# A change to a kernel

A Trainium2 kernel in raw Bass. Each change is traced through the code before it is run; then its result is given, and at the end why.

## The inputs

From the reference program:

~~~python
D_MODEL = 1024
BATCH = 1
SEQ = 256
DEPTH = 1
HEAD_DIM = 64
MIX_WIDTH = D_MODEL
A_WIDTH = MIX_WIDTH // 2
B_WIDTH = MIX_WIDTH - A_WIDTH
A_HEADS = A_WIDTH // HEAD_DIM
B_HEADS = B_WIDTH // (2 * HEAD_DIM)
DIL_PATTERNS = ((128, 1), (512, 4), (2048, 16))
BAND_BLOCK = 128
Q_BLOCK = 128
N_EXPERTS = 32
TOP_K = 4
D_FF = D_MODEL
SWIGLU_LIMIT = 7.0
SWIGLU_ALPHA = 1.702
MOE_BLOCK = 128
RMS_EPS = 1e-6
ATTN_SCALE = HEAD_DIM ** -0.5
IN_SIZES = (A_WIDTH, A_WIDTH, A_WIDTH, B_WIDTH, B_WIDTH, B_WIDTH)
IN_WIDTH = sum(IN_SIZES)
IN_SPLITS = tuple(int(v) for v in np.cumsum(IN_SIZES)[:-1])
DEPTH_2 = 2
GRID_W = 64
CTX_LEN = 256
N_Q_HEADS = 8
N_KV_HEADS = 2
GQA_GROUP = N_Q_HEADS // N_KV_HEADS
HEAD_DIM_2 = 128
ATTN_WIDTH = N_Q_HEADS * HEAD_DIM_2
KV_WIDTH = N_KV_HEADS * HEAD_DIM_2
ROPE_THETA = 10000.0
ROPE_FREQS = HEAD_DIM_2 // 4
ATTN_SCALE_2 = 1.0 / math.sqrt(HEAD_DIM_2)
GMLP_WIDTH = D_MODEL
GMLP_GROUPS = 4
GMLP_GROUP_DIM = GMLP_WIDTH // GMLP_GROUPS
def setup_inputs(seed=0):
    out = dict(first_inputs(seed))
    for name, value in second_inputs(seed + 1).items():
        if name != "x":
            out[name + "_2"] = value
    return out
def setup_inputs(seed=0):
    import zlib
    import numpy as np
    out = dict(_drawn_inputs(seed))
    spreads = {}
    factors = {'norm1_g': 2.817,
     'a_q_norm_g': 8.0,
     'a_k_norm_g': 8.0,
     'b_q_norm_g': 5.135,
     'b_k_norm_g': 4.755,
     'lambda_q1': 8.0,
     'lambda_q2': 2.914,
     'diff_norm_g': 4.555,
     'b_router': 4.59,
     'b_gate_up': 8.0,
     'b_down': 8.0,
     'ctx_2': 3.116,
     'q_norm_g_2': 8.0,
     'k_norm_g_2': 8.0,
     'conv_b_2': 7.909,
     'conv_norm_b_2': 8.0}
    for name, (base, spread) in spreads.items():
        noise = np.random.default_rng([zlib.crc32(name.encode()), seed]).standard_normal(out[name].shape)
        drawn = base * np.exp(spread * noise) if base else spread * noise
        out[name] = jnp.asarray(drawn.astype(out[name].dtype))
    for name, factor in factors.items():
        out[name] = (out[name] * factor).astype(out[name].dtype)
    return out
~~~

## The kernel

This version passes the check below. Parts that the changes do not touch are left out, as marked.

~~~python
from contextlib import ExitStack, contextmanager
import numpy as np
import concourse.bass as bass
from concourse import mybir
F32 = mybir.dt.float32
I32 = mybir.dt.int32
U32 = mybir.dt.uint32
ALU = mybir.AluOpType
ACT = mybir.ActivationFunctionType
AX = mybir.AxisListType.X
P = 128
D = 1024
KD = D // P
SEQ = 256
# ... lines 15 to 17 left out
NE, TOPK = 32, 4
# ... lines 19 to 25 left out
CPE = 12
# ... lines 27 to 32 left out
TAPS = 31
PADT = TAPS // 2
SEGW = SEQ + 2 * PADT
# ... lines 36 to 49 left out
HEAVY = ([("cg", k) for k in range(KD)] + [("qkv", i) for i in range(6)] + [("gu", i) for i in range(4)]
# ... lines 51 to 56 left out
def _place():
# ... lines 58 to 60 left out
    after = {("cg", 0): [("h", 3)], ("gu", 0): [("turn", 5)], ("qkv", 4): [("turn", 0)], ("qkv", 5): [("turn", 2)],
# ... lines 62 to 79 left out
        w = PLACES[w]
        now = 10 * e + MOMENT[w]
        ready = lambda s: all(done.get(d, now) <= now - (14 if s == ("mu",) else 2) for d in after.get(s, []))
        if w in "AB":
            slots = 2 * (NBLK - START) - 1
            quota = -(-(2 * (e - START) + (w == "B")) * len(HEAVY) // (slots + 2))
            if heavy and ready(heavy[0]) and len(HEAVY) - len(heavy) < quota:
                place[e, w] = heavy.pop(0)
                done[place[e, w]] = now
        else:
            for s in light:
                if ready(s):
                    light.remove(s)
                    place[e, w] = s
                    done[s] = now
                    break
    assert not heavy and not light, (heavy, light)
    return place
# ... lines 98 to 103 stand in the diff
    def put(name, n, dram=None):
        nonlocal c, d
        CH[name] = c
        c += n
        if dram is None:
            DRAM[name] = d
            d += n
        else:
            DRAM[name] = dram
    put("w_in", 12)
    put("pair", 2 * PAIRG)
    put("w_out", 4)
    put("pair2", 2 * PAIRL)
    CH["moe"] = c
    DRAM["moe"] = d
    d += NE * CPE
    CX = d
    d += len(HEAVY)
    for e in range(NBLK):
        for ci in range(CPE):
# ... lines 124 to 130 stand in the diff
                put(("cx", PLACE[e, w]), 1, CX + HEAVY.index(PLACE[e, w]))
    CH["after_moe"] = c
    DRAM["after_moe"] = d
    for l in range(LAYERS):
        put(("cg", l), 8)
        put(("gu", l), 4)
        put(("gv", l), 4)
        for br in ("gmlp", "attn", "conv"):
            if br == "attn":
                put(("qkv", l), 6)
            for n in range(2):
                put(("gate", br, l, n), 2)
                put(("out", br, l, n), 2)
        put(("w_out", l), 4)
        for h in range(2):
            put(("ff1", l, h), 8)
            put(("ff2", l, h), 8)
    CH["total"] = c
    DRAM["total"] = d
_plan()
COL = {}
def _cols():
    c = 0
    def put(name, n):
        nonlocal c
        COL[name] = c
        c += n
    put("cond", 24)
    put("b_ada", 48)
    put("norm1", 8)
    put("norm2", 8)
    put("qk_a", 2)
    put("qk_b", 2)
    put("diff", 1)
    for l in range(LAYERS):
        for n, w in (("ada_b", 48), ("mix_pre", 8), ("mix_post", 8), ("gmlp_norm", 8), ("conv_b", 8),
                     ("conv_g", 8), ("conv_nb", 8), ("ffn_pre", 8), ("ffn_post", 8), ("conv_w", TAPS * 8)):
            put((n, l), w)
# ... lines 169 to 172 left out
def _cst():
    c = 0
    for name, n in (("ident", 128), ("ones", 128), ("tri", 128), ("iota", 2 * CAP), ("iotae", NE), ("index", 1), ("lane", 1), ("fold", 32), ("pairsel", 2), ("cos", 128),
# ... lines 176 to 182 left out
class Signals:
    def __init__(self, nc, ctx, known, per):
        self.nc, self.ctx, self.known, self.per = nc, ctx, known, per
        self.sems, self.count, self.marks, self.newper = {}, {}, {}, {}
        self.tag, self.i, self.prefix, self.asked = None, None, "", -1
    def sem(self, name):
        if name not in self.sems:
            self.sems[name] = self.ctx.enter_context(self.nc.semaphore(name))
        return self.sems[name]
    def mark(self, name, *keys, inc=1):
        name = self.prefix + name
        self.count[name] = self.count.get(name, 0) + inc
        for key in keys:
            assert (self.prefix, key) not in self.marks, key
            self.marks[self.prefix, key] = (name, self.count[name], self.tag)
        return self.sem(name), inc
    def at(self, key, lag=0):
        found = self.known.get((self.prefix, key)) or self.known.get(("", key))
        if found is None:
            assert not self.known, key
            return self.sem("unknown"), 1
        name, v, tag = found
        step, trips = self.per.get((tag, name), (0, 1))
        if tag is not None and tag == self.tag:
            v -= lag * step
            assert v >= 1, (key, v)
            return self.sem(name), self.i * step + v
        return self.sem(name), v + step * (trips - 1)
    def last(self, name):
        name = self.prefix + name
        if self.tag is None:
            return self.sem(name), self.count[name]
        return self.sem(name), self.i * self.per.get((self.tag, name), (1, 1))[0] + self.count[name]
    @contextmanager
    def loop(self, eng, tag, trips):
        start = dict(self.count)
        self.tag = self.prefix + tag
# ... lines 220 to 228 left out
def build(nc, args, known, per):
    stream, mods_d, mods2_d, cols_d, rows_d, cst_d, x_d, ctx_d, ws_d, wr_d, bd_d, bgu_d, out_d = args
    with ExitStack() as ctx:
        def sb(name, shape, dt=F32):
            return ctx.enter_context(nc.sbuf_tensor(name, shape, dt))
# ... lines 234 to 238 left out
        x = sb("x", [P, TT, D])
        mod = sb("mod", [P, 48])
        modb = sb("modb", [P, 2, 48])
        aff = sb("aff", [P, 8, KD])
        cond = sb("cond", [P, 24])
        stats = sb("stats", [P, NSTAT])
        area = sb("area", [P, AREA])
        flag = sb("flag", [P, 2], I32)
        idx = sb("idx", [P, TT + 1, 8], U32)
        row_at = sb("row_at", [P, TT * TOPK], U32)
        slot_at = sb("slot_at", [P, 2], U32)
        ps = ctx.enter_context(nc.psum_tensor("ps", [P, 8, 512], F32))
        rows_h = nc.dram_tensor("input_rows", (2 * SEQ, 512), F32).ap()
        rows_y = nc.dram_tensor("expert_rows", (STORED * CAP, D), F32).ap()
        K = Signals(nc, ctx, known, per)
        mark, at, last = K.mark, K.at, K.last
        landed = [K.sem(f"weights_landed{s}") for s in range(RING)]
        inputs_stored = K.sem("input_rows_stored")
        inputs_came = [K.sem(f"input_rows_came{s}") for s in range(2)]
# ... lines 258 to 263 stand in the diff
        def v(off, *shape):
            n = int(np.prod(shape))
            assert off + n <= AREA, (off, n)
            ap = area[:, off:off + n]
            if len(shape) == 2:
                ap = ap.rearrange("p (a b) -> p a b", a=shape[0])
            if len(shape) == 3:
                ap = ap.rearrange("p (a b c) -> p a b c", a=shape[0], b=shape[1])
            return ap
        stat_at = {}
        stat_n = [0]
        def stat(key, n=1):
            if isinstance(key, tuple) and key[-1] in ("ms", "rt", "rstd"):
                key = key[:-1] + ("ssq",)
            if key not in stat_at:
                stat_at[key] = stat_n[0]
                stat_n[0] += n
                assert stat_n[0] <= NSTAT, stat_n
            return stats[:, stat_at[key]:stat_at[key] + n]
# ... lines 283 to 287 left out
        B1 = 2048
# ... lines 289 to 321 left out
        pick = v(B1 + 13269, TT, NE)
        gpick = v(B1 + 13333, TT, NE)
        eqb = v(B1 + 13397, TT, NE)
        gateT = v(B1 + 13461, SEQ)
        counts = v(B1 + 13717, NE)
        most = v(B1 + 13749, 8)
        came = [v(at_, D) for at_ in (25088, 26112, 18880, 19904)]
        gate2h = v(20928, 512)
        at_row = v(22704, TT, TOPK, NE)
        at_slot = v(22960, TT, TOPK)
        kept = v(22968, TT, TOPK)
        dgy = v(B1 + 2048, KD, P)
        gate2b = v(B1 + 3072, D)
        wr = v(23808, KD, NE)
        bdn = v(24064, D)
        mods = v(25088, 2, KD * MODW)
        def sums_at(e):
            return [m // MODG for m, at_ in enumerate(MOD_AT) if at_ is not None and at_ in ((e - 1, 1), (e, 0)) and m % MODG == MODG - 1]
# ... lines 340 to 350 stand in the diff
        def landing(m):
            n = m - LATE if m < HALF else m - HALF
            return (middle_landed if m < HALF else later_landed)[m % 2], 16 * (1 + n // 2)
        part2l = con("distB", 2 * MODC * P).rearrange("p (s n) -> p s n", s=2)
        part2lt = con("distB", MODC * P, 2 * MODC * P)
        hTc = v(B1 + 2048, KD, SEQ)
        gvc = v(B1 + 13760, TT, D)
        mergedc = v(B1 + 13760, KD, SEQ)
        glpc = v(18880, KD, SEGW)
        prc = v(21680, 512)
        ptc = v(22192, TT, SEQ)
        rsc = v(21680, SEQ)
        uTc = v(27136, KD, SEQ)
        tqc = v(27136, 4, 512)
        yc = v(27136, TT, D)
        qTc = v(29184, KD, SEQ)
        xnc = v(29184, TT, D)
        dgc = v(29184, KD, P)
# ... lines 369 to 372 left out
        def cvp(m):
            return v(21168 if m == 0 else 18880 + 2 * SEGW * (m - 1), 2, SEQ)
# ... lines 375 to 381 left out
        glp = v(10240, KD, 2, SEGW)
# ... lines 383 to 398 left out
        spill_landed = [K.sem(f"spill_weights_landed{s}") for s in range(RING)]
# ... lines 400 to 410 left out
        def _(pe):
# ... lines 412 to 429 left out
            def chunk(c):
                if c > K.asked:
                    pe.wait_ge(landed[c % RING], 16 * (c // RING + 1))
                    K.asked = c
                return ring[:, c % RING]
            def closed(ins, key, c, last_of_chunk, last_of_group):
                if last_of_chunk:
                    ins.then_inc(*mark("weights_used", ("chunk", c), *([("full", key)] if last_of_group else [])))
                elif last_of_group:
                    ins.then_inc(*mark("product_full", ("full", key)))
            def features(first, kgs, rhs, n, key, j0=0, nb=4, ready=None):
                for j in range(nb):
                    b = claim("acc", (key, j0 + j))
                    for k in range(4 * kgs):
                        if ready and j == 0:
                            pe.wait_ge(*at(ready[k]))
                        w = chunk(first + k // 4)
# ... lines 447 to 449 left out
            def tokens(first, kgs, lhs, tiles, key, ready=None, then=None):
                for t in range(tiles):
                    b = claim("acc", (key, t))
                    for k in range(4 * kgs):
                        if ready and t == 0:
                            pe.wait_ge(*at(ready[k]))
                        w = chunk(first + k // 4)
# ... lines 457 to 460 left out
            def close_sums(key, chunks, b):
                for m, g in enumerate(chunks):
# ... lines 463 to 482 left out
            for g in range(3):
                tokens(CH["w_in"] + 2 * g, 2, lambda k, t: hT1[:, k, t * P:(t + 1) * P], TT, ("proj", g),
# ... lines 485 to 487 left out
            def later_products():
                for g in range(3, 6):
                    for t in range(TT):
                        key = (("proj", g), t)
                        b = claim("side", key)
                        for k in range(KD):
                            c = CH["w_in"] + 2 * g + k // 4
                            w = chunk(c)
# ... lines 496 to 499 left out
            def pair_products():
                for n in range(PAIRG + PAIRL):
                    b = claim("side", ("pair", n))
                    pe.wait_ge(*at("condb"))
                    for k in range(KD):
                        c = (CH["pair"] + 2 * n if n < PAIRG else CH["pair2"] + 2 * (n - PAIRG)) + k // 4
                        w = chunk(c)
# ... lines 507 to 516 left out
            def fold_pair(n):
# ... lines 518 to 523 left out
                for j in range(4):
                    i = mm(ps[:, b, c0 + 2 * j:c0 + 2 * j + 2], pairb[n][:, j * P:(j + 1) * P], con("pairsel", 2), start=True, stop=True)
# ... lines 526 to 572 left out
            for k in range(KD):
                turn(lambda t: o1[:, t, k * P:(k + 1) * P], ("oT", k), TT, ["oA" if k < 4 else "oB"])
            for g in range(2):
                features(CH["w_out"] + 2 * g, 2, lambda k: hT1[:, k, :], SEQ, "mix", 4 * g,
                         ready=None if g else [("drained", ("oT", k)) for k in range(KD)])
# ... lines 578 to 626 left out
            def context_heavy(step, second):
# ... lines 628 to 630 left out
                if step == ("cg", 0):
# ... lines 632 to 636 left out
                n = CH["cx", step]
                w = chunk(n).rearrange("p a (b n) -> p (a b) n", n=SEQ)
# ... lines 639 to 648 left out
                ins.then_inc(*mark("weights_used", ("chunk", n), ("full", key)))
# ... lines 650 to 692 left out
                if kind in ("mu", "var"):
                    pe.wait_ge(*at(("C", "cv") if kind == "mu" else ("C", "cvsq")))
                    for k in range(KD):
                        ins = mm(ps[:, b, 0:SEQ], ones, cvc(k) if kind == "mu" else uTc[:, k, :], start=(k == 0), stop=(k == KD - 1))
                    ins.then_inc(*mark("mixed_full", ("full", key)))
                if kind == "bc":
                    pe.wait_ge(*at(("C", "dg")))
                    for j in range(4):
                        ins = mm(quarter(j), ones, dgc[:, 4 * i + j], start=True, stop=True)
                    ins.then_inc(*mark("spread_full", ("full", key)))
            def context_at(e):
                def work(place):
                    step = PLACE.get((e, place))
                    if place == "A" and e < TT:
                        totals_begin(e)
                    if step and place in "AB":
                        context_heavy(step, place == "B" and e < STORED)
                    elif step:
# ... lines 711 to 716 stand in the diff
                    base = 16 * (2 * NE * (K.spill_pass) + ci // RING + 1)
                    pe.wait_ge(spill_landed[ci % RING], K.i * 32 + base)
                return ring[:, ci % RING]
            def half(h):
                return slice(CAP * h, CAP * h + CAP)
            def project(tag, e, name, bank, first):
                for k in range(KD):
                    w = expert_chunk(e, first + k // 2, k % 2 == 0)
                    for h in range(2):
                        i = mm(ps[half(h), bank, :], xT[:, k % 4, half(k // 4)], w[:, 2 * (k % 2) + h, :],
                               start=False, stop=(k == KD - 1))
                    if k % 2:
                        i.then_inc(*mark("weights_used", (tag, "chunk", first + k // 2), *([(tag, name)] if k == KD - 1 else [])))
            def biases(tag, before):
                pe.wait_ge(*before("row"))
                for n in range(4):
                    r = slice(NE * n, NE * n + NE)
                    i = mm(ps[half(n % 2), (GATE, UP)[n // 2], :], pickrow[r, :], bgu[r, :], start=True, stop=False)
# ... lines 735 to 761 left out
            def expert(tag, e, before, scattered, weighed, upcoming, sums, work):
# ... lines 763 to 805 left out
                    if upcoming:
                        pe.wait_ge(*at((tag, "xT")))
                    for g in sums_at(e):
                        pe.wait_ge(*at(("folded", g)))
                        for r in range(4):
                            i = mm(ps[32 * r:32 * r + 32, TURN, 0:2 * MODG * MODC], con("fold", 32),
                                   folded[:, g % 2, r].rearrange("p f s -> p (f s)"), start=True, stop=True)
                    i.then_inc(*mark("modulation_full", (tag, "sums")))
                pe.wait_ge(*at((tag, "act")))
                for c in range(4):
                    i = nc.tensor.transpose(ps[:, GATE, c * P:(c + 1) * P], actb[:, c * P:(c + 1) * P], ident)
                i.then_inc(*mark("hidden_turned", (tag, "aTr")))
                work("B")
                work("l2")
                pe.wait_ge(*at((tag, "actT")))
                for k in range(KD):
                    w = expert_chunk(e, 8 + k // 2, k % 2 == 0)
                    for h in range(2):
# ... lines 824 to 830 stand in the diff
                    pe.wait_ge(*at((done, "y")))
                    pe.wait_ge(*at((done, "y+", 1) if t == 0 else (("end", tag), "y+", 0)))
                    scatter(("end", tag), t)
            def idle(place):
                pass
            pe.wait_ge(*at("bgu"))
            first = ("first", "moe")
            pe.wait_ge(*at((first, "sel")))
            gather(first)
            for n in range(PAIRG + 2, PAIRG + PAIRL):
                fold_pair(n)
            turn_rows(first)
            pe.wait_ge(*at(("drained", ("pairs", PAIRG))))
            for e in range(NBLK):
                prev = ("moe", e - 1) if e else first
                expert(("moe", e), e, lambda key: at((prev, key)), e > STORED, e >= STORED, e < NE, True, context_at(e))
            ending("moe", ("moe", NE))
            for e in range(NBLK, NBLK + 8):
# ... lines 849 to 852 left out
            with nc.tensor.If(over > 0):
                K.prefix = "spill_"
                for p in range(1, NPASS):
                    tag = f"moe{p}"
                    K.spill_pass = p - 1
                    pe.wait_ge(*at((("end", f"moe{p - 1}" if p > 1 else "moe"), "y+", 1)))
# ... lines 859 to 862 left out
                    with K.loop(pe, tag, NE):
                        expert(tag, None, lambda key: at((tag, key), lag=1), True, True, True, False, idle)
                    ending(tag, tag)
                pe.wait_ge(*at((("end", f"moe{NPASS - 1}"), "y+", 1)))
                K.prefix = ""
            for b in (0, 1, 2, 3, 6, 7):
                users.pop(b, None)
            for l in range(LAYERS):
# ... lines 871 to 882 left out
                for g in range(4):
                    features(CH["cg", l] + 2 * g, 2, hx, N, (L, "cg"), 4 * g,
# ... lines 885 to 887 left out
                for g in range(2):
                    features(CH["gu", l] + 2 * g, 2, hx, N, (L, "gu"), 4 * g)
                for g in range(2):
                    tokens(CH["gv", l] + 2 * g, 2, lambda k, t: hT[:, k, t * P:(t + 1) * P], nt, (L, "gv", g))
# ... lines 892 to 900 left out
                def branch(br, src, ready, between=None, after_gate=None):
                    for g in range(2):
                        if g and between:
                            between()
                        features(CH["gate", br, l, g], 2, hx, N, (L, "gate", br), 4 * g)
                        if g == 0 and after_gate:
                            after_gate()
                        features(CH["out", br, l, g], 2, lambda k: src[:, k, 0:N], N, (L, "out", br), 4 * g,
                                 ready=None if g else ready)
                branch("gmlp", uT, [(L, "usv", f) for f in range(KD)], after_gate=spatial)
                for g in range(3):
                    tokens(CH["qkv", l] + 2 * g, 2, lambda k, t: hT[:, k, t * P:(t + 1) * P],
# ... lines 913 to 929 left out
                def turn_probs(h, seg):
                    nk = 4 if seg == 0 else 2
                    key = (L, h, seg)
                    par = units.index((h, seg)) % 2
                    for t in range(TT):
                        turn(lambda j: tmp[:, 2 * par + t, j * P:(j + 1) * P], (key, "pt", t), nk, [(key, "p", t)])
                def average(h, seg):
# ... lines 937 to 939 left out
                    par = units.index((h, seg)) % 2
# ... lines 941 to 986 left out
                def parts(c, key, halves, between):
                    bs = [claim("acc", (key, j)) for j in range(4)]
                    for n, (lo, hi) in enumerate(halves):
                        between(n)
                        for j in range(4):
                            for k in range(KD):
                                if j == 0:
                                    pe.wait_ge(*at(("drained", ((L, "h2", n), k))))
                                w = chunk(c + k // 4)
# ... lines 996 to 999 left out
                def mixed(t, g):
                    b = claim("acc", ((L, "wo", g), t))
                    for k in range(KD):
                        if t == 0 and g == 0:
                            pe.wait_ge(*at((L, "merged", k)))
                        c = CH["w_out", l] + 2 * g + k // 4
                        i = mm(ps[:, b, :], merged[:, k, t * P:(t + 1) * P], chunk(c)[:, k % 4, :], start=(k == 0), stop=(k == KD - 1))
# ... lines 1007 to 1012 left out
                if l == 0:
                    parts(CH["ff1", l, 0], (L, "ff1", 0), ((SEQ, 2 * SEQ), (0, SEQ)),
                          lambda n: turned_rows((L, "h2", 1), (L, "xn2"), 0, TT) if n else None)
                    later_sums(MODS // MODG - 1, 1)
                else:
                    parts(CH["ff1", l, 0], (L, "ff1", 0), ((0, P), (P, SEQ)),
                          lambda n: turned_rows((L, "h2", n), (L, "xn2"), n, n + 1))
                for hf in range(2):
                    for g in range(4):
                        if g or hf:
                            features(CH["ff1", l, hf] + 2 * g, 2, hf_, nf * P, (L, "ff1", hf), 4 * g)
# ... lines 1024 to 1027 left out
                    for g in range(2):
# ... lines 1029 to 1033 left out
                        tokens(CH["ff2", l, hf] + 4 * g, 4, lambda k, t: hid[:, k, t * P:(t + 1) * P], nf, (L, "ff2", hf, g),
# ... lines 1035 to 1037 left out
        def _(dve):
# ... lines 1039 to 1132 left out
                V.tensor_copy(condb[:, :, 32 * s:32 * s + 32], cond[:, 8 + 8 * s:16 + 8 * s].unsqueeze(2).to_broadcast([P, KD, 32])).then_inc(*mark("vector_steps", *(["condb"] if s else [])))
# ... lines 1134 to 1190 left out
                V.tensor_copy(ov, ps[:, B(key), 0:256].rearrange("p (t d) -> p t d", t=TT)).then_inc(*mark("vector_steps", ("drained", key)))
# ... lines 1192 to 1233 left out
            for k in range(KD):
                dve.wait_ge(*at(("full", ("oT", k))))
                g = col("diff") if k >= 4 else 1.0
                TS(hT1[:, k, :], ps[:, B(("oT", k)), 0:SEQ], g, None, ALU.mult).then_inc(*mark("turned_read", ("drained", ("oT", k))))
# ... lines 1238 to 1259 left out
                V.tensor_copy(idxf[:, t, :], idx[:, t, :]).then_inc(*mark("vector_steps"))
# ... lines 1261 to 1290 left out
                V.tensor_copy(gate[:, 0:NE, t], gpick[:, t, :]).then_inc(*mark("vector_steps"))
# ... lines 1292 to 1297 left out
            def busiest():
# ... lines 1299 to 1302 left out
                V.tensor_copy(flag[:, 1:2], idx[:, TT, 0:1]).then_inc(*mark("vector_steps"))
                V.tensor_copy(stat("top"), idx[:, TT, 0:1]).then_inc(*mark("vector_steps"))
# ... lines 1305 to 1308 left out
                TS(onehot[:, NE:NBLK], con("index", 1), stat("top"), None, ALU.is_equal).then_inc(*mark("vector_steps"))
                TS(eqb[:, 0, :], con("iotae", NE), stat("top"), None, ALU.is_equal).then_inc(*mark("vector_steps"))
# ... lines 1311 to 1316 left out
                    V.tensor_reduce(table[:, NE, :], pick, AX, ALU.add).then_inc(*mark("vector_steps"))
# ... lines 1318 to 1341 left out
            def modulation_parts(at_):
                if at_ in MOD_AT:
                    m = MOD_AT.index(at_)
# ... lines 1345 to 1377 left out
            def context_taps():
                w = lambda k, tap: col(("conv_w", 0), tap * 8 + k)
                for m in range(KD // 2):
                    for tap in range(TAPS):
                        for k in (2 * m, 2 * m + 1):
                            src = glpc[:, k, tap:tap + SEQ]
# ... lines 1384 to 1393 left out
            after_cg = [at_ for at_, step in PLACE.items() if step == ("cg", KD - 1)][0][0]
            def context_fill(e, n):
                if e > after_cg:
                    for _ in range(n):
                        if next(ctaps, 0) == 0:
                            return
            def pairs(a):
                return a.rearrange("p (a q) -> p a q", a=2)
            def context_heavy(step):
                kind, i = step[0], step[-1]
                key = ("C",) + step
                if kind in ("gate", "wo") or step == ("qkv", 1):
                    if step == ("wo", 3):
                        r = rstd_of(("C", "y"), TT, D)
                        dve.wait_ge(*at(("drained", ("C", "bc", 1))))
                        for t in range(TT):
                            STT(yc[:, t, :], yc[:, t, :], r[:, t:t + 1], bcc, ALU.mult, ALU.mult).then_inc(*mark("vector_steps"))
                            dve.wait_ge(*last("vector_steps"))
                            TT_(ctxr[:, t, :], ctxr[:, t, :], yc[:, t, :], ALU.add).then_inc(*mark("x_updated", ("L0", "x1", TT + t)))
# ... lines 1413 to 1418 stand in the diff
                    if i == KD - 1:
                        dve.wait_ge(*last("products_taken"))
                if kind in ("gu", "gv"):
                    if step == ("gu", 0):
                        dve.wait_ge(*at(("full", ("C", "turn", 5))))
                    dve.wait_ge(*at(("sq", key)))
                    TS(tbc, tbc, 0.044715, 1.0, ALU.mult, ALU.add).then_inc(*mark("vector_steps"))
                    dve.wait_ge(*last("vector_steps"))
                    TT_(tbc, tbc, ps[:, b, :], ALU.mult).then_inc(*mark("cubics_ready", ("cub", key)))
                    dve.wait_ge(*at(("gs", key)))
                    dst = uTc[:, 2 * i:2 * i + 2, :] if kind == "gu" else gvc[:, :, SEQ * i:SEQ * i + SEQ]
                    TT_(dst, pairs(tbc), pairs(ps[:, b, :]), ALU.mult).then_inc(*mark("products_taken", ("drained", key)))
                    if step == ("gv", 3):
                        dve.wait_ge(*at(("C", "gvq")))
                        V.tensor_reduce(stat((("C", "gv"), "ssq"), TT), stat(("C", "gvq"), 8).rearrange("p (t i) -> p t i", t=TT), AX, ALU.add).then_inc(*mark("vector_steps", ("ssq", ("C", "gv"))))
                        r = rstd_of(("C", "gv"), TT, D)
                        for t in range(TT):
                            j = TS(gvc[:, t, :], gvc[:, t, :], r[:, t:t + 1], None, ALU.mult)
# ... lines 1437 to 1456 left out
                        dve.wait_ge(*last("vector_steps"))
                        TT_(dst, dst, pairs(tbc), ALU.add).then_inc(*mark("products_taken", ("drained", key), *([("C", "merged")] if step == ("out", "conv", 3) else [])))
                    dve.wait_ge(*last("products_taken"))
                    if step == ("out", "attn", 3):
                        TT_(modb[:, 1, 16:24], mod2[:, 0, 1, 16:24], col(("ada_b", 0), 16, 8), ALU.add).then_inc(*mark("vector_steps"))
                        dve.wait_ge(*last("vector_steps"))
                        TT_(aff[:, 5], modb[:, 1, 16:24], col(("mix_post", 0), 0, 8), ALU.mult).then_inc(*mark("vector_steps"))
                        dve.wait_ge(*last("vector_steps"))
                        for k in range(KD):
                            j = TS(dgc[:, k], ident, aff[:, 5, k:k + 1], None, ALU.mult)
                        j.then_inc(*mark("diagonals", ("C", "dg")))
            def context_light(step):
                kind, i = step[0], step[-1]
                key = ("C",) + step
                if kind in ("turn", "prob", "avg", "bc"):
                    return
                if step == ("h", 0):
                    dve.wait_ge(*last("modulation_read"))
# ... lines 1475 to 1482 stand in the diff
                dve.wait_ge(*at(("full", key)))
                b = B(key)
                if kind == "h":
                    for j in range(2):
                        k = 2 * i + j
                        n = TS(hTc[:, k, :], ps[:, b, j * SEQ:(j + 1) * SEQ], aff[:, 1, k:k + 1], modb[:, 1, k:k + 1], ALU.mult, ALU.add)
                    n.then_inc(*mark("modulated", ("drained", key)))
                if kind == "score":
                    V.tensor_reduce(stat(("C", "nm"), TT), pairs(ps[:, b, :]), AX, ALU.max, negate=True).then_inc(*mark("maxima_ready", ("C", "nm", i)))
                    dve.wait_ge(*at(("drained", key)))
                    V.reciprocal(stat(("C", "rd"), TT), stat(("C", "den"), TT)).then_inc(*mark("vector_steps"))
                    dve.wait_ge(*last("vector_steps"))
                    TT_(pairs(prc), pairs(prc), stat(("C", "rd"), TT).unsqueeze(2).to_broadcast([P, TT, SEQ]), ALU.mult).then_inc(*mark("probs_ready", ("C", "p", i)))
                if kind == "sv":
                    for j in range(2):
                        f = 2 * i + j
                        bs = rows[:, ROW["bs"] + P * i:ROW["bs"] + P * i + P].unsqueeze(1).to_broadcast([P, TT, P])
                        STT(pairs(smc), pairs(ps[:, b, j * SEQ:(j + 1) * SEQ]), col(("gmlp_norm", 0), f), bs, ALU.mult, ALU.add).then_inc(
# ... lines 1501 to 1539 left out
                V.tensor_reduce(at_slot, at_row, AX, ALU.add).then_inc(*mark("vector_steps"))
# ... lines 1541 to 1563 left out
            def expert(tag, e, before, scattered, weighed, upcoming, main, work):
# ... lines 1565 to 1620 left out
                if not upcoming:
# ... lines 1622 to 1625 left out
                    dve.wait_ge(*at((tag, "chunk", CPE - 1)))
# ... lines 1627 to 1641 left out
            first = ("first", "moe")
            choose(first, 0)
            V.tensor_reduce(onehot[:, 0:NE], ident.rearrange("p (r e) -> p e r", e=NE), AX, ALU.add).then_inc(*mark("vector_steps"))
# ... lines 1645 to 1651 left out
            for e in range(NBLK):
                prev = ("moe", e - 1) if e else first
                expert(("moe", e), e, lambda key: at((prev, key)), e > STORED, e >= STORED, e < NE, True, context_at(e))
            for t in range(TT):
                tag = ("end", "moe")
# ... lines 1657 to 1663 left out
            with nc.vector.If(over > 0):
                K.prefix = "spill_"
                V.memset(yacc, 0.0).then_inc(*mark("vector_steps"))
                dve.wait_ge(*last("vector_steps"))
                for p in range(1, NPASS):
                    tag = f"moe{p}"
# ... lines 1670 to 1674 left out
                    dve.wait_ge(*at((("moe", NBLK - 1), "bias")) if p == 1 else last("row_picked"))
                    V.tensor_copy(pickrow, onehot[:, 0:1].to_broadcast([P, CAP])).then_inc(*mark("row_picked", (("first", tag), "row")))
                    dve.wait_ge(*at((("first", tag), "rows")))
                    with K.loop(dve, tag, NE) as e:
# ... lines 1679 to 1684 left out
                K.prefix = ""
# ... lines 1686 to 1712 left out
            for l in range(LAYERS):
# ... lines 1714 to 1724 left out
                V.memset(glp[:, :, :, 0:PADT], 0.0).then_inc(*mark("vector_steps"))
                dve.wait_ge(*last("vector_steps"))
                V.memset(glp[:, :, :, SEQ + PADT:SEGW], 0.0).then_inc(*mark("vector_steps"))
# ... lines 1728 to 1739 left out
                for k in range(KD):
                    ka, kb = ((L, "cg"), 2 * k), ((L, "cg"), 2 * k + 1)
                    dve.wait_ge(*at(("full", ka)))
                    dve.wait_ge(*at(("drained", kb)))
                    TT_(glp[:, k, 0:ns, PADT:PADT + SEQ], segs(ps[:, B(ka), 0:N]), segs(tmp[:, k % 4, 0:N]), ALU.mult).then_inc(*mark("products_taken", ("drained", ka)))
# ... lines 1745 to 2000 left out
        def _(act):
# ... lines 2002 to 2008 left out
            def sumsq(key, tiles, junk, ready=()):
                for r in ready:
                    act.wait_ge(*at(r))
                for t, src in enumerate(tiles):
# ... lines 2013 to 2059 left out
            for h in range(B_HEADS):
# ... lines 2061 to 2073 left out
                A(pairb[h], ps[:, B(("pair", h)), :], ACT.Identity).then_inc(*mark("products_copied", ("drained", ("pair", h))))
# ... lines 2075 to 2079 left out
            def pair_sums(n):
                act.wait_ge(*at(("full", ("pair", n))))
                act.wait_ge(*at(("full", ("pairs", n - 2)) if n > PAIRG + 1 else ("part", MOD1 - 1)))
                A(pairb[n], ps[:, B(("pair", n)), :], ACT.Identity).then_inc(*mark("products_copied", ("drained", ("pair", n))))
# ... lines 2084 to 2108 left out
            def context_heavy(step):
# ... lines 2110 to 2115 left out
                earlier = [p for p in HEAVY[:HEAVY.index(step)] if p[0] not in ("gate", "wo") and p != ("qkv", 1)]
                if earlier and kind != "wo" and step != ("qkv", 1):
                    act.wait_ge(*at(("drained", ("C",) + earlier[-1])))
                if kind == "cg":
# ... lines 2120 to 2200 left out
            def expert(tag, weighed, upcoming, store, work):
# ... lines 2202 to 2222 left out
                act.wait_ge(*at((tag, "chunk", CPE - 1)))
# ... lines 2224 to 2232 left out
            rows_in(("first", "moe"))
            context_squares()
            for e in range(NBLK):
                expert(("moe", e), e >= STORED, e < NE, (e,), context_at(e))
            act.wait_ge(*at("flag"))
            over = nc.scalar.value_load(flag[0:1, 0:1], min_val=0, max_val=1)
            with nc.scalar.If(over > 0):
                K.prefix = "spill_"
                for p in range(1, NPASS):
                    tag = f"moe{p}"
                    A(stat(("primer", tag)), stat(("x1", "rt"), TT)[:, 0:1], ACT.Identity).then_inc(*mark("outputs_ready"))
                    rows_in(("first", tag))
                    with K.loop(act, tag, NE):
                        expert(tag, True, True, None, idle)
                K.prefix = ""
            for l in range(LAYERS):
# ... lines 2249 to 2262 left out
                for k in range(KD):
                    kb = ((L, "cg"), 2 * k + 1)
                    act.wait_ge(*at(("full", kb)))
                    if k >= 4:
                        act.wait_ge(*at(("drained", ((L, "cg"), 2 * k - 8))))
# ... lines 2268 to 2275 left out
                for n in range(len(items) + 1):
                    if n < len(items):
                        key, dst, w_ = items[n]
                        act.wait_ge(*at(("full", key)))
                        act.wait_ge(*at(("drained", items[n - 4][0]) if n >= 4 else ("drained", ((L, "cg"), 8 + 2 * n))))
# ... lines 2281 to 2370 left out
                        act.wait_ge(*at(("full", key)))
                        if j >= 8:
                            act.wait_ge(*at((L, "hid", hf, j - 8)))
                        elif hf:
                            act.wait_ge(*at((L, "hid", 0, j + 8)))
                        A(tmp[:, j % 8, 0:NF], ps[:, B(key), 0:NF], ACT.Relu).then_inc(*mark("relus_ready", ("drained", key)))
                    if hf == 0:
                        spread(1)
                        for g in range(2):
                            for t in range(nf):
                                key = ((L, "ff2", 0, g), t)
                                act.wait_ge(*at(("full", key)))
                                A(yb[:, t, 512 * g:512 * g + 512], ps[:, B(key), :], ACT.Identity).then_inc(*mark("products_copied", ("drained", key)))
                for t in range(nf):
                    sumsq(((L, "y", 1), t), [yb[:, t, :]], junkb, [("drained", ((L, "ff2", 1, 1), t))])
                    if l + 1 < LAYERS:
                        sumsq(((f"L{l + 1}", "n1"), t), rowsx[t:t + 1], junkb, [(L, "x2", t)])
        @block.gpsimd
# ... lines 2389 to 2394 stand in the diff
                if n < NBLK:
                    pool.wait_ge(*at(("found", n)))
                    pool.wait_ge(*at((("moe", n - 3) if n > 2 else ("first", "moe"), "xTr")))
                    nc.gpsimd.indirect_dma_start(xes[n % 2], None, rows_h, bass.IndirectOffsetOnAxis(ap=slot_at[:, n % 2:n % 2 + 1], axis=0)).then_inc(inputs_came[n % 2], 16)
            pool.wait_ge(*at("row_at"))
            pool.wait_ge(rows_stored, 32 * STORED)
            for n in range(TT * TOPK):
                if n >= 4:
                    pool.wait_ge(*at(("taken", n - 4)))
                t, j = n % TT, n // TT
                nc.gpsimd.indirect_dma_start(came[n % 4], None, rows_y, bass.IndirectOffsetOnAxis(ap=row_at[:, TOPK * t + j:TOPK * t + j + 1], axis=0)).then_inc(rows_came[n % 4], 16)
            pool.wait_ge(*at(("L0", "xn", 0)))
            for l in range(LAYERS):
                N = SEQ
                L = f"L{l}"
                def load_sums(m):
                    if m > LATE + 1:
                        pool.wait_ge(*at(("part2", m - 2)))
# ... lines 2413 to 2415 left out
                for br in ("attn", "conv"):
                    for f in range(KD):
# ... lines 2418 to 2421 left out
                        if l == 0 and (br, f) in (("attn", 0), ("conv", 3), ("conv", 4)):
                            load_sums(HALF + 1 + (("attn", 0), ("conv", 3), ("conv", 4)).index((br, f)))
        @block.sync
        def _(sp):
            used = K.sem("weights_used")
            def load(c, slot_, sem):
                sp.dma_start(ring[:, slot_], stream[c].rearrange("p (k n) -> p k n", k=4)).then_inc(sem, 16)
            def one(c, d):
                if c >= RING:
                    sp.wait_ge(used, c - RING + 1)
                load(d, c % RING, landed[c % RING])
# ... lines 2433 to 2435 left out
                sp.dma_start(mods[:, g % 2], mods_d[g]).then_inc(mods_landed[g % 2], 16)
            end, cut = CH["total"], CH["after_moe"]
            for g in range(EARLY):
                load_mod(g)
            for c in range(CH["moe"]):
                one(c, c)
                for g in {6: (6, 7), 7: (8,), 8: (9, 10), 9: (11,), 10: (12,), 11: (13,), 12: (14,), 13: (15,)}.get(c, ()):
                    load_mod(g)
            sp.wait_ge(*at(("part", MOD1 - 1)))
            def context(e, place):
                step = PLACE.get((e, place))
                if step and place in "AB":
                    one(CH["cx", step], DRAM["cx", step])
            for e in range(NBLK):
                if e == NE:
                    sp.wait_ge(*at("flag"))
                    top = nc.sync.value_load(flag[0:1, 1:2], min_val=0, max_val=NE - 1)
                for ci in range(CPE):
# ... lines 2454 to 2460 stand in the diff
            over = nc.sync.value_load(flag[0:1, 0:1], min_val=0, max_val=1)
            with nc.sync.If(over > 0):
                sp.wait_ge(used, CH["after_moe"])
                again = K.sem("spill_weights_used")
                for ci in range(CPE):
                    if ci >= RING:
                        sp.wait_ge(again, ci - RING + 1)
                    load(DRAM["moe"] + ci, ci % RING, spill_landed[ci % RING])
                for p in range(NPASS - 1):
                    with sp.Fori(0 if p else 1, NE) as e:
                        for ci in range(CPE):
                            sp.wait_ge(again, e * CPE + (CPE * NE * p + ci - RING + 1))
                            load(e * CPE + (DRAM["moe"] + ci), ci % RING, spill_landed[ci % RING])
                sp.wait_ge(again, CPE * NE * (NPASS - 1))
            shift = DRAM["after_moe"] - cut
            nxt_c = cut
            while nxt_c % RING:
                one(nxt_c, nxt_c + shift)
# ... lines 2479 to 2484 left out
            for c in range(full_ * RING, end):
                one(c, c + shift)
# ... lines 2487 to 2491 left out
            sp.wait_ge(K.sem("stored"), 16 * TT)
    return K
def _constants():
# ... lines 2495 to 2501 left out
    c[:, CST["index"]] = p % NE
# ... lines 2503 to 2517 left out
        at = P * t
# ... lines 2519 to 2525 left out
def kernel(**inputs):
# ... lines 2527 to 2529 left out
    stream = np.empty((DRAM["total"], P, 2048), np.float32)
    def put(name, w):
        c = _chunks(w)
        at = DRAM[name]
        stream[at:at + len(c)] = c
# ... lines 2535 to 2538 left out
    put("w_in", a["w_in"][0])
    put("pair", a["ada_w_2"][0][:, 0:512 * PAIRG])
    put("w_out", a["w_out"][0])
    put("pair2", a["ada_w_2"][0][:, 512 * PAIRG:512 * (PAIRG + PAIRL)])
    for e in range(NE):
        at = DRAM["moe"] + CPE * e
        gu = a["w_gate_up"][0, e]
        for n, w in enumerate((gu[:, 0:D], gu[:, D:2 * D], a["w_down"][0, e])):
            stream[at + 4 * n:at + 4 * n + 4] = w.reshape(4, 2, P, D).transpose(0, 2, 1, 3).reshape(4, P, 2048)
    for l in range(LAYERS):
        w = a["w_in_2"][l]
        cg = w[:, 3584:5632].reshape(D, 2, KD, P).transpose(0, 2, 1, 3).reshape(D, 2 * D)
        put(("cg", l), cg)
        put(("gu", l), w[:, 1536:2560])
        put(("gv", l), w[:, 2560:3584])
        put(("qkv", l), w[:, 0:1536])
        for br, off, out in (("attn", 0, "w_attn_o_2"), ("gmlp", 1024, "w_gmlp_o_2"), ("conv", 2048, "w_conv_o_2")):
            for n in range(2):
                put(("gate", br, l, n), w[:, 5632 + off + 512 * n:5632 + off + 512 * n + 512])
                put(("out", br, l, n), a[out][l][:, 512 * n:512 * n + 512])
        put(("w_out", l), a["w_out_2"][l])
        for h in range(2):
            put(("ff1", l, h), a["w_ff1_2"][l][:, 2048 * h:2048 * h + 2048])
            put(("ff2", l, h), a["w_ff2_2"][l][2048 * h:2048 * h + 2048])
    w = a["w_in_2"][0]
    out_of = {"attn": (0, a["w_attn_o_2"][0]), "gmlp": (1024, a["w_gmlp_o_2"][0]), "conv": (2048, a["w_conv_o_2"][0])}
    for step in HEAVY:
        kind, i = step[0], step[-1]
        if kind == "cg":
# ... lines 2568 to 2576 left out
        stream[DRAM["cx", step]] = part.reshape(KD, P, SEQ).transpose(1, 0, 2).reshape(P, 2048)
# ... lines 2578 to 2598 left out
    arrays = {
        "stream": stream,
# ... lines 2601 to 2612 left out
    def program(known, per):
        nc = bacc.Bacc("TRN2", target_bir_lowering=False, num_devices=1)
        args = [nc.dram_tensor(n, w.shape, F32, kind="ExternalInput").ap() for n, w in arrays.items()]
        args.append(nc.dram_tensor("out", (P, TT, D), F32, kind="ExternalOutput").ap())
# ... lines 2617 to 2621 left out
~~~

## The check

Each version is built for the chip and then run in the instruction-level simulator with its race detector on. The run must end, and the outputs must be finite and agree with the reference within bounds. A version can fail by a data race, a semaphore race, a deadlock, NaN or inf, wrong values, a read of memory that it has not written, or a refusal by the build. The simulator fills memory that was never written with NaN and refuses most reads of bytes that still belong to an earlier tile.

## Change 1, to the kernel above

~~~diff
--- before.py
+++ after.py
@@ -98,6 +98,7 @@
 PLACE = _place()
 CH = {}
 DRAM = {}
+SPARE = [(0, ci) for ci in range(8, 12)]
 def _plan():
     c = 0
     d = 0
@@ -124,7 +125,8 @@
             for w in "AB" if ci == 8 else "":
                 if (e, w) in PLACE:
                     put(("cx", PLACE[e, w]), 1, CX + HEAVY.index(PLACE[e, w]))
-            put(("moe", e, ci), 1, DRAM["moe"] + (e * CPE if e < NE else 0) + ci)
+            if (e, ci) not in SPARE:
+                put(("moe", e, ci), 1, DRAM["moe"] + (e * CPE if e < NE else 0) + ci)
     for e in range(NBLK, NBLK + 8):
         for w in "AB":
             if (e, w) in PLACE:
@@ -258,6 +260,7 @@
         rows_stored = K.sem("expert_rows_stored")
         rows_came = [K.sem(f"expert_rows_came{s}") for s in range(4)]
         shared_landed = K.sem("shared_modulation_landed")
+        spare_landed = K.sem("spare_weights_landed")
         later_landed = [K.sem(f"later_modulation_landed{s}") for s in range(2)]
         middle_landed = [K.sem(f"middle_modulation_landed{s}") for s in range(2)]
         mods_landed = [K.sem(f"modulation_weights_landed{s}") for s in range(2)]
@@ -340,11 +343,12 @@
         def part1(g):
             return v(B1 + 14336 if g == EARLY - 1 else MODW * (g % EARLY if g < EARLY else g - EARLY), MODW)
         condb = v(B1 + 4096, KD, 64)
-        pairb = [v(B1 + 4608, 512), v(B1 + 7168, 512)] * 2 + [v(27136, 512), v(27648, 512)] * 2
+        pairb = [v(B1 + 4608, 512), v(B1 + 7168, 512)] * 2 + [v(29184, 512), v(29696, 512)] * 2
         part2 = v(B1 + 15808, MODC, MODC * P)
         part2t = v(B1 + 16320, 2 * MODC * P)
         folded = rows[:, 0:256].rearrange("p (g r f s) -> p g r f s", g=2, r=4, f=MODG * MODC)
         mods2 = v(25088, KD, MODC * P)
+        spare = [v(at_, 4, 512) for at_ in (25088, 27136, 15808, 18880)]
         modsl = [v(8192, KD, MODC * P), v(23008, KD, MODC * P)]
         modsm = [modsl[0], v(20960, KD, MODC * P)]
         HALF = LATE + MODG // 2
@@ -711,6 +715,10 @@
                         context_light(step)
                 return work
             def expert_chunk(e, ci, wait_it):
+                if not K.prefix and (e, ci) in SPARE:
+                    n = SPARE.index((e, ci))
+                    pe.wait_ge(spare_landed, 16 * (n + 1))
+                    return spare[n]
                 if not K.prefix:
                     return chunk(CH["moe", e, ci])
                 if wait_it:
@@ -824,7 +832,7 @@
                         i = mm(ps[half(h), APART if apart else DOWN, :], actT[:, k % 4, half(k // 4)], w[:, 2 * (k % 2) + h, :],
                                start=(k == 0), stop=(k == KD - 1))
                     if k % 2:
-                        i.then_inc(*mark("weights_used", (tag, "chunk", 8 + k // 2)))
+                        i.then_inc(*mark("spare_used" if (e, 8 + k // 2) in SPARE else "weights_used", (tag, "chunk", 8 + k // 2)))
                 work("l3")
             def ending(tag, done):
                 for t in range(TT):
@@ -1413,6 +1421,10 @@
                     return
                 dve.wait_ge(*at(("full", key)))
                 b = B(key)
+                if step == ("cg", 0):
+                    dve.wait_ge(*at((("moe", 0), "chunk", CPE - 1)))
+                    V.memset(glpc[:, :, 0:PADT], 0.0).then_inc(*mark("vector_steps"))
+                    V.memset(glpc[:, :, SEQ + PADT:SEGW], 0.0).then_inc(*mark("vector_steps"))
                 if kind == "cg":
                     dve.wait_ge(*at(("C", "sig", i)))
                     TT_(glpc[:, i, PADT:PADT + SEQ], ps[:, b, 0:SEQ], tbc[:, 0:SEQ], ALU.mult).then_inc(*mark("products_taken", ("drained", key)))
@@ -1475,8 +1487,6 @@
                     TT_(modb[:, 1, 0:16], mod2[:, 0, 1, 0:16], col(("ada_b", 0), 0, 16), ALU.add).then_inc(*mark("vector_steps"))
                     dve.wait_ge(*last("vector_steps"))
                     STT(aff[:, 1], modb[:, 1, 8:16], 1.0, col(("mix_pre", 0), 0, 8), ALU.add, ALU.mult).then_inc(*mark("vector_steps"))
-                    V.memset(glpc[:, :, 0:PADT], 0.0).then_inc(*mark("vector_steps"))
-                    V.memset(glpc[:, :, SEQ + PADT:SEGW], 0.0).then_inc(*mark("vector_steps"))
                     dve.wait_ge(*last("vector_steps"))
                 if kind == "mu":
                     context_fill(NBLK, 1000)
@@ -2389,6 +2399,10 @@
         def _(pool):
             pool.wait_ge(*at("x1"))
             pool.wait_ge(*at(("part", MOD1 - 1)))
+            for n, (e, ci) in enumerate(SPARE):
+                if n == 2:
+                    pool.wait_ge(*at(("full", ("oT", KD - 1))))
+                pool.dma_start(spare[n], stream[DRAM["moe"] + CPE * e + ci].rearrange("p (k n) -> p k n", k=4)).then_inc(spare_landed, 16)
             pool.wait_ge(inputs_stored, 64)
             for e in range(NBLK):
                 n = e + 2
@@ -2454,7 +2468,8 @@
                     if ci == 8:
                         context(e, "A")
                         context(e, "B")
-                    one(CH["moe", e, ci], DRAM["moe", e, ci] if e < NE else top * CPE + (DRAM["moe"] + ci))
+                    if (e, ci) not in SPARE:
+                        one(CH["moe", e, ci], DRAM["moe", e, ci] if e < NE else top * CPE + (DRAM["moe"] + ci))
             for e in range(NBLK, NBLK + 8):
                 for place in "AB":
                     context(e, place)
~~~

### Trace

1. The hunks, in order.
 - `SPARE`: (0,8), (0,9), (0,10), (0,11), the four down-projection chunks of expert 0.
 - `_plan`: those four get no `CH` number; later ring numbers drop by four.
 - `spare_landed`: one new semaphore.
 - `pairb`: second pair of buffers moves from 27136/27648 to 29184/29696. `spare`: views of 2048 columns at 25088, 27136, 15808, 18880.
 - `expert_chunk`: waits `spare_landed` at 16*(n+1) and returns `spare[n]`.
 - Down product: marks `spare_used` in place of `weights_used`.
 - DVE heavy step ("cg", 0): takes over two `glpc` border memsets, behind a wait for the last chunk of ("moe", 0). They leave light step ("h", 0).
 - Pool: four DMAs into `spare`, all incrementing `spare_landed` by 16.
 - SP: skips the four chunks.

2. Ring numbering. For e=0, chunks 0..7 get consecutive `CH` numbers, then any ("cx", ...) of the `ci == 8` point, then e=1 starts. SP runs the same order: `context(e, "A")` and `context(e, "B")` stay outside the new `if`, and `one` is skipped for the same set. Slot and count both come from `c`, so the load `c % RING` and the wait `16 * (c // RING + 1)` agree. No hole remains.

3. Does `used` still count right? SP waits `used >= c - RING + 1`, with one `weights_used` increment expected per ring chunk. The four spare chunks occupy no number and increment `spare_used`. At the spill, `sp.wait_ge(used, CH["after_moe"])` falls by the same four. In the spill `e` is None, so `(None, 8 + k // 2)` is not in `SPARE` and `weights_used` is marked under the prefix as before. The counts close.

4. DRAM numbers. `put` with a `dram` argument does not advance `d`; `d += NE * CPE` reserves every expert block beforehand. Pool reads `stream[DRAM["moe"] + CPE * e + ci]`, which for e=0 is DRAM["moe"] + 8..11. The host writes w_down at `at + 4 * n` with n=2, the same four. `shift = DRAM["after_moe"] - cut` uses the new cut, so the later stream is right too.

5. Shape and index. `spare[n]` is (P, 4, 512), as a ring slot is. The reader uses `w[:, 2 * (k % 2) + h, :]`, indices 0..3. The DMA source is [P, 4, 512]. Issuing a plain F32 load from Pool is legal.

6. The semaphore of the four loads. Pool issues, for n=0 and 1 with no wait between:
 `pool.dma_start(spare[n], ...).then_inc(spare_landed, 16)`
 then waits `("full", ("oT", KD - 1))`, a PE signal, and issues n=2 and n=3 back to back. Nowhere does Pool wait on `spare_landed`. PE waits:
 n=0: `spare_landed >= 16`; n=1: >= 32; n=2: >= 48; n=3: >= 64.
 Can the wait at 16 be met without DMA 0 having landed in full? By the Trainium skill's DMA page, each of the 16 engines posts its own +1 when its share lands, nothing orders the engines among each other, and two DMAs in flight on one semaphore let a wait for the first pass on increments of the second.

7. A hand run. Suppose fourteen engines finish both DMA 0 and DMA 1 while engines 14 and 15 have finished neither: the count is 28. PE waits for 16 and passes, with the partitions of two engines in `spare[0]` not yet loaded. Wait 32 is met only by all of DMAs 0 and 1 if DMA 2 has not been issued, but nothing holds DMA 2 back until they land: the wait before it is on the oT product alone, which says nothing about `spare_landed`. Wait 48 has DMA 3 in flight beside DMA 2. Only wait 64, the total of all four, is unambiguous.

8. Does some other order hide this? PE reads `spare[0]` in the down part of expert 0, behind `(tag, "act")`. Pool does `pool.wait_ge(inputs_stored, 64)` after the four issues, then gathers, but that counts other DMAs. Activation of expert 0 depends on x rows and ring weights loaded by SP, on other semaphores. The printed lines show no link to the landing of DMA 0. Time may well make all four land early, yet timing is not ordering, and Pool queue order does not make one of these loads land before the next is issued or counted.

9. How does the passing code handle the same pattern? It has `landed[s]` per ring slot, `rows_came[n % 4]`, `inputs_came[n % 2]` and `mods_landed[g % 2]`: one semaphore per slot in flight. Its printed shared waits, `inputs_stored` 64, `rows_stored` 32 * STORED and `stored` 16 * TT, look like waits for totals. The waits at 16, 32 and 48 on `spare_landed` have no such form.

10. Memory of the spares. `spare[0]` is 25088..27136, under `mods`; Pool waits `("part", MOD1 - 1)`, the last early modulation product, before issuing. `came[0]` and `came[1]` are in it too, but are filled only after `rows_stored` reaches 32 * STORED. `mods2` also begins at 25088; its use is in left-out lines. `spare[1]` is 27136..29184; the old `pairb` views ended at 28160, and moving them to 29184 clears it. `uTc`, `yc` and `tqc` at 27136 belong to later context steps.

11. `pairb` at 29184..30208 now lies over `qTc`, `xnc` and `dgc`. Is `xnc` written while pairs are being folded? Its writer is in left-out lines, so this stays open and carries little weight.

12. `spare[2]` is 15808..17856. `counts` begins at 15765 and ends at 15797, and `most` begins there with width 8, ending 15805: clear. `part2` starts at 17856: clear. `part1(EARLY - 1)` at 16384 is finished by the part wait, as far as the printed lines show. `gvc` takes this place at context step gv, which follows cg in `HEAVY`. `spare[3]` is 18880..20928; `gate2h` starts at 20928: clear.

13. `glpc` covers 18880..21168, so its borders overlap `spare[3]`. The memsets now follow `at((("moe", 0), "chunk", CPE - 1))`, which is marked by the PE matmul that last reads `spare[3]`. Could that wait deadlock? ("cg", 0) follows ("h", 3), one light step among at least four, with quota counted from `START`; its exact expert is left out, but an expert after 0 is what the spacing suggests. The two memsets touch disjoint bytes. The wait left in ("h", 0) still covers the STT on `aff`. The interior write of `glpc` does not meet the borders. Tap reads come after the `products_taken` wait of step 7 of cg, far behind.

14. Weighing. Ring counts, stream indices and the moved memsets close. The placement of `xnc` and `mods2` is unseen. The fault that the printed lines show outright is step 6: waits 16, 32 and 48 on a semaphore shared by DMAs in flight together, which different increments can meet. It is present in the structure on every schedule and first met at the down part of expert 0. The forecast is a semaphore race on `spare_landed`; a plain data race on a spare buffer is the next possibility.

Verdict before the run: it fails with a semaphore race (chance of passing: 9 in 100).

### Result

The version failed with a semaphore race.

~~~text
SemaphoreRace: PE (I-1030) waits for semaphore $115 spare_weights_landed >= 16, which can be met by Pool (I-18009) (incremented it to 16) and also by Pool (I-18013) (incremented it to 64): on hardware the wait may pass after either.
~~~

## Trying a fix

Steps 6 and 7 found this fault. PE (I-1030) is the wait for `spare[0]`; Pool (I-18009) is the first of the four loads, to 16, and Pool (I-18013) the last, to 64. A repair needs one semaphore per buffer, which also cures the waits at 32 and 48.

~~~diff
--- before.py
+++ after.py
@@ -261,5 +261,5 @@
         rows_came = [K.sem(f"expert_rows_came{s}") for s in range(4)]
         shared_landed = K.sem("shared_modulation_landed")
-        spare_landed = K.sem("spare_weights_landed")
+        spare_landed = [K.sem(f"spare_weights_landed{n}") for n in range(len(SPARE))]
         later_landed = [K.sem(f"later_modulation_landed{s}") for s in range(2)]
         middle_landed = [K.sem(f"middle_modulation_landed{s}") for s in range(2)]
@@ -718,5 +718,5 @@
                 if not K.prefix and (e, ci) in SPARE:
                     n = SPARE.index((e, ci))
-                    pe.wait_ge(spare_landed, 16 * (n + 1))
+                    pe.wait_ge(spare_landed[n], 16)
                     return spare[n]
                 if not K.prefix:
@@ -2403,5 +2403,5 @@
                 if n == 2:
                     pool.wait_ge(*at(("full", ("oT", KD - 1))))
-                pool.dma_start(spare[n], stream[DRAM["moe"] + CPE * e + ci].rearrange("p (k n) -> p k n", k=4)).then_inc(spare_landed, 16)
+                pool.dma_start(spare[n], stream[DRAM["moe"] + CPE * e + ci].rearrange("p (k n) -> p k n", k=4)).then_inc(spare_landed[n], 16)
             pool.wait_ge(inputs_stored, 64)
             for e in range(NBLK):
~~~

Each semaphore now receives exactly 16, from one DMA, and PE waits for all of it, so no other load can meet the wait. Three more semaphores are needed; the message's $115 suggests room below 256. The main risk is a data race that the first fault hid: `spare[0]` against `mods2`, the moved `pairb` against `xnc`, or `spare[2]` and `spare[3]` against earlier users in left-out lines. That keeps the chance moderate. Chance of passing: 62 in 100.

The patched version passed the check.

The run confirms the cause: with one semaphore per buffer no race is reported, though the patched version was not run on a chip. The patch cures the fault and adds no order between the loads, so it gives up no overlap and no part of the change; its cost is three more semaphores. The try says that a repair needs one semaphore per buffer, which is too strict: holding back each later load until the earlier ones have landed, or having PE wait for the full 64 before its first read of a spare, would also remove the ambiguous waits, but with more order than the change needs. The forecast's worries over `mods2`, `xnc` and earlier users of the spares rested on left-out lines; none showed as a fault.

## Why change 1 failed

The deciding rule is stated by the Trainium skill's DMA page: each of the 16 engines posts its own +1, and two DMAs in flight on one semaphore let a partial wait pass early; the page's advice is one semaphore per in-flight slot. Before the change these chunks came through the ring, with `landed[c % RING]` per slot and a reload held behind `used`. By the same page PE on a chip could multiply partly loaded expert 0 weights.

The trace in hindsight. The forecast was right. Step 6 decided it and step 7 carried it through. The message pairs the first wait with the increment to 64, while the hand run used the second load; both follow from the same missing order. Steps 10 and 11 left `mods2` and `xnc` open because the use of `mods2` and the writer of `xnc` are in left-out lines, and step 13 guessed the expert at which ("cg", 0) falls. The patched version keeps the placements and the moved memsets, so its pass settles those doubts for the simulator, not for a chip.

To carry over. When a change adds several DMAs that signal one semaphore, check whether any wait is for less than the total of all that may have been issued by then; if so, give each its own semaphore, wait for that total, or hold the later issues until the loads that the wait counts have landed.
